# A change to a kernel

A Trainium2 kernel in raw Bass. Each change is traced through the code before it is run; then its result is given, and at the end why.

## The inputs

From the reference program:

~~~python
D_MODEL = 1024
BATCH = 1
SEQ = 1024
DEPTH = 2
DEC_BATCH = 8
DEC_SEQ = 1
PAST_LEN = 2048
PAGE_SIZE = 128
N_A = DEPTH // 2
N_B = DEPTH - N_A
GLA_HEADS = 4
GLA_DK = D_MODEL // 2 // GLA_HEADS
GLA_DV = (3 * D_MODEL // 4) // GLA_HEADS
GLA_QK = GLA_HEADS * GLA_DK
GLA_V = GLA_HEADS * GLA_DV
GLA_RANK = 16
GLA_TAU = 16.0
GLA_CHUNK = 64
HEAD_DIM = 64
DIL_KV_HEADS = 4
DIL_PAIRS = ((128, 1), (512, 4), (2048, 16))
N_GROUPS = len(DIL_PAIRS)
WIN_MAX = max(w for w, _ in DIL_PAIRS)
B_Q = N_GROUPS * DIL_KV_HEADS * HEAD_DIM
B_KV = DIL_KV_HEADS * HEAD_DIM
MEM_TOKENS = 256
MEM_HEADS = 4
MEM_Q = MEM_HEADS * HEAD_DIM
A_SPLITS = [GLA_QK, 2 * GLA_QK, 2 * GLA_QK + GLA_V, 2 * GLA_QK + 2 * GLA_V,
            2 * GLA_QK + 2 * GLA_V + GLA_RANK]
A_IN = 2 * GLA_QK + 2 * GLA_V + GLA_RANK + MEM_Q
A_OUT = GLA_V + MEM_Q
B_IN = B_Q + MEM_Q
B_OUT = B_KV + MEM_Q
D_FF = -(-8 * D_MODEL // (3 * 256)) * 256
ROPE_THETA = 10000.0
EPS = 1e-6
def setup_inputs(seed: int = 0) -> dict:
    key = jax.random.key(seed)
    ks = iter(jax.random.split(key, 32))
    def nrm(shape, scale):
        return jax.random.normal(next(ks), shape, jnp.float32) * scale
    def gain(shape):
        return 1.0 + nrm(shape, 0.05)
    win_rows = min(WIN_MAX, PAST_LEN)
    return {
        "x_prompt": nrm((BATCH, SEQ, D_MODEL), 1.0),
        "x_sample": nrm((DEC_BATCH, DEC_SEQ, D_MODEL), 1.0),
        "state_gla": nrm((N_A, DEC_BATCH, GLA_HEADS, GLA_DK, GLA_DV), 0.5),
        "cache_win_k": nrm((DEC_BATCH, win_rows, DIL_KV_HEADS, HEAD_DIM), 1.0),
        "cache_win_v": nrm((DEC_BATCH, win_rows, DIL_KV_HEADS, HEAD_DIM), 1.0),
        "cache_mem_k": nrm((DEPTH, DEC_BATCH, MEM_TOKENS, MEM_HEADS, HEAD_DIM), 1.0),
        "cache_mem_v": nrm((DEPTH, DEC_BATCH, MEM_TOKENS, MEM_HEADS, HEAD_DIM), 1.0),
        "mem_prompt": nrm((BATCH, MEM_TOKENS, D_MODEL), 1.0),
        "norm1": gain((DEPTH, D_MODEL)),
        "norm2": gain((DEPTH, D_MODEL)),
        "a_w_in": nrm((N_A, D_MODEL, A_IN), D_MODEL ** -0.5),
        "a_w_gate2": nrm((N_A, GLA_RANK, GLA_QK), GLA_RANK ** -0.5),
        "a_b_gate": nrm((N_A, GLA_QK), 0.1),
        "a_g_onorm": gain((N_A, GLA_DV)),
        "a_w_out": nrm((N_A, A_OUT, D_MODEL), A_OUT ** -0.5),
        "kv_norm": gain((D_MODEL,)),
        "w_kv": nrm((D_MODEL, 2 * B_KV), D_MODEL ** -0.5),
        "g_k": gain((HEAD_DIM,)),
        "b_w_in": nrm((N_B, D_MODEL, B_IN), D_MODEL ** -0.5),
        "b_g_q": gain((N_B, HEAD_DIM)),
        "b_w_out": nrm((N_B, B_OUT, D_MODEL), B_OUT ** -0.5),
        "mem_norm": gain((DEPTH, D_MODEL)),
        "w_mem_kv": nrm((DEPTH, D_MODEL, 2 * MEM_Q), D_MODEL ** -0.5),
        "g_mem_q": gain((DEPTH, HEAD_DIM)),
        "g_mem_k": gain((DEPTH, HEAD_DIM)),
        "w_ffn_gu": nrm((DEPTH, D_MODEL, 2 * D_FF), D_MODEL ** -0.5),
        "w_ffn_down": nrm((DEPTH, D_FF, D_MODEL), D_FF ** -0.5),
    }
def setup_inputs(seed=0):
    import zlib
    import numpy as np
    out = dict(_drawn_inputs(seed))
    spreads = {}
    factors = {'b_g_q': 8.0, 'g_mem_q': 8.0}
    for name, (base, spread) in spreads.items():
        noise = np.random.default_rng([zlib.crc32(name.encode()), seed]).standard_normal(out[name].shape)
        drawn = base * np.exp(spread * noise) if base else spread * noise
        out[name] = __import__('jax').numpy.asarray(drawn.astype(out[name].dtype))
    for name, factor in factors.items():
        out[name] = (out[name] * factor).astype(out[name].dtype)
    return out
~~~

## The kernel

This version passes the check below. Parts that the changes do not touch are left out, as marked.

~~~python
from contextlib import ExitStack
import numpy as np
import concourse.bass as bass
from concourse import mybir
F32 = mybir.dt.float32
F32R = mybir.dt.float32r
BF16 = mybir.dt.bfloat16
U8 = mybir.dt.uint8
ACT = mybir.ActivationFunctionType
ALU = mybir.AluOpType
AX = mybir.AxisListType
P = 128
D = 1024
KT = D // P
SEQ, NB = 1024, 8
T = SEQ + NB
CH = T // 3
NCH = 3
MEM = 256
HD = 64
H = 4
DV = 192
NBLK = SEQ // P
# ... lines 24 to 26 left out
WSLOT = 3
NSTAGE = 5
NWIN = 129
GROUPS = ((P, 1), (512, 4), (2048, 16))
# ... lines 31 to 104 left out
    before = {0: blk - 1 if blk >= 1 else None, 1: blk - 4 if blk >= 4 else None, 2: None}[g]
# ... lines 106 to 112 left out
def trunk_program(nc, x_d, mem_d, w_d, gu_d, dn_d, cst_d, lvl_d, tri_d, gain_d, gate2_d, rope_d, state_d,
# ... lines 114 to 116 left out
    with ctx:
        def at(name, shape, offset, dt=F32):
            return nc.alloc_sbuf_tensor_at(name, shape, dt, offset=offset)
# ... lines 120 to 123 left out
        ROW = T * 4
        O_W = 16512
# ... lines 126 to 128 left out
        O_X = O_W + 36864
        x_hi = at("x_hi", [P, KT, T], O_X, F32R)
        x_lo = at("x_lo", [P, KT, T], O_X + KT * ROW, F32R)
        O_H = O_X + 2 * KT * ROW
# ... lines 133 to 145 left out
        O_L = O_C + 18144
# ... lines 147 to 156 left out
        O_V = O_L + 8 * ROW
        mq_a = at("mq_a", [P, 2, T], O_H)
# ... lines 159 to 218 left out
        g_sum = at("g_sum", [P, GT * P], O_X + 62112)
        z_hl = [at("z_hl0", [P, 2, 1024], O_L + 42144, F32R), at("z_hl1", [P, 2, 1024], O_L + 12384, F32R)]
        d_raw = at("d_raw", [P, 2, 4 * GT * P], O_W)
        T_AT = (O_W + 12288, O_W + 24672) + tuple(O_X + 192 + 12384 * i for i in range(5)) + (O_L, O_L + 34016)
        t_in = [at(f"t_in{i}", [P, GT, 2, HT], o, F32R) for i, o in enumerate(T_AT)]
        a_smp = at("a_smp", [P, H, NB], O_H + 5 * ROW + 9216)
# ... lines 225 to 233 stand in the diff
        O_S = O_H + 5 * ROW + 10400
        o_junk = at("o_junk", [P, DV], O_S)
        o_st = at("o_st", [P, 2, H], O_S + 768)
        g_smp = at("g_smp", [P, 6, NB], O_S + 832)
        sel8 = at("sel8", [NB, P], O_S + 1056)
        o_ss = at("o_ss", [P, 2, NBLK], O_S + 1568)
        O_WS = O_W + 12288
        st_ring = [at("st_ring0", [P, NB, DV], O_X + 28736), at("st_ring1", [P, NB, DV], O_WS + 8224)]
        k_one = at("k_one", [P, H, 2, P], O_WS)
        q_one = at("q_one", [P, H, 2, P], O_WS + 20480)
        v_one = at("v_one", [P, H * DV], O_H + 5 * ROW)
        zt = at("zt", [P, T], O_X + 8128)
        gate_bufs = [(at("z_0", [P, T], O_H + 5 * ROW + 5120)[:], at("zt_0", [P, T], O_C + 12608)[:])] + [(z, zt[:]) for z in (ring[:, 0], ring[:, 1], at("z_3", [P, T], O_WS + 4096)[:])]
        cks = [at("ck_a", [P, 2, NB, MEM], O_X + 20480), at("ck_b", [P, 2, NB, MEM], O_H)]
        cvs = [[at("cv_a0", [P, NB, MEM], O_X + 49216), at("cv_a1", [P, NB, MEM], O_WS + 8192)],
               [at("cv_b0", [P, NB, MEM], O_H + 16384), at("cv_b1", [P, NB, MEM], O_H)]]
        q_blks = [at("q_blk_a", [P, 2, NB, 32], O_WS + 20480), at("q_blk_b", [P, 2, NB, 32], O_C + 4416)]
        p_blks = [at("p_blk_a", [P, 2, NB, 32], O_WS + 22528), at("p_blk_b", [P, 2, NB, 32], O_C + 8512)]
        dps = [at("dp_a", [P, MEM], O_X + 47168), at("dp_b", [P, MEM], O_C + 3104)]
        dst4s = [at("dst4_a", [P, 4], O_S + 1024), at("dst4_b", [P, 4], O_H + 32768)]
        banks = [bank(i) for i in range(8)]
        mem_bk = banks[7][:, 0:MEM]
        g_spill = nc.dram_tensor("g_spill", [P, 6, T], F32, kind="Internal").ap()
# ... lines 257 to 275 left out
        s_spill = [sem("gate_spilled0"), sem("gate_spilled1")]
# ... lines 277 to 280 left out
        s_z, s_zb, s_zt, s_la, s_as = (sem("gla_" + n) for n in (
            "gates", "gates_kept", "gate_terms", "log_decays", "sample_decays"))
        s_df, s_ex, s_mu, s_ss, s_cp, s_sz, s_kt, s_kv, s_st, s_go, s_fsum = (sem("gla_" + n) for n in (
            "log_totals", "decays", "decayed", "level_scores", "scores_kept", "scores_cleared", "keys_kept", "updates", "states", "outs", "or_ffn_weight_sums"))
        s_gst, s_sin, s_sout = sem("gla_state_written"), sem("sample_states_landed"), sem("sample_states_written")
        s_prep, s_sx, s_sxk, s_su, s_sn, s_so, s_sst, s_sy = (sem("sample_" + n) for n in (
            "operands_made", "operands_turned", "operands_kept", "updates", "states", "outs", "outs_normed", "outs_gated"))
        s_tlo, s_dhi = sem("ffn_blocks_low"), sem("ffn_down_hi")
        s_gland, s_gsmp, s_orm, s_osc, s_otp, s_y, s_chi, s_clo = (sem(n) for n in (
            "gate_landed", "sample_gates_landed", "out_rstds", "out_normed", "outs_turned", "outs_gated", "mix_hi", "mix_split"))
        s_rope, s_rsw, s_rc, s_rs_ = (sem("rope_" + n) for n in ("landed", "swapped", "cos", "sin_and_sum"))
# ... lines 292 to 301 left out
        s_tst1, s_tl6, s_tl7, s_tl8 = sem("blocks_stored1"), sem("blocks_landed6"), sem("blocks_landed7"), sem("blocks_landed8")
        s_cache = sem("cache_landed")
        s_sc, s_mx, s_nb, s_pe, s_ra, s_pn, s_pt, s_ptk, s_po, s_pok = (sem("mem_" + n) for n in (
            "scores", "max", "bias", "exps", "sums_inverted", "probs", "probs_turned", "probs_kept", "outs", "outs_kept"))
        s_qz, s_qb, s_dsc, s_dnb, s_dpe, s_dra, s_dpn, s_dpt, s_dptk, s_dpo, s_dpok = (sem("step_mem_" + n) for n in (
            "cleared", "queries", "scores", "bias", "exps", "sums_inverted", "probs", "probs_turned", "probs_kept", "outs", "outs_kept"))
        s_fp, FP0 = s_kv, NBLK * H
        s_fu, FU0 = s_st, NBLK * H
        s_fhi, FHI0 = s_ex, H
        s_flo, FLO0 = s_df, 7 * H
        s_traw, TRAW0 = s_la, H
        s_thi, THI0 = s_as, H
        TLO0 = DHI0 = 0
        s_dlo, DLO0 = s_su, 2 * H
        s_tst, TST0 = [s_gst, s_tst1], [16 * H, 0]
        s_tl, TL0 = [s_sin, s_sout, s_spill[0], s_spill[1], s_gland, s_gsmp, s_tl6, s_tl7, s_tl8], [64, 64, 48, 48, 128, 16, 0, 0, 0]
        s_hs, HS0 = s_x, 16
        s_fw, FW0 = [s_mem[0], s_mem[1], s_gate2, s_lvl], 16
        FWN = (JFF + 8, JFF + 8, JFF, JFF)
        NORM_A1, NORM_A2, NORM_KV, NORM_B2 = (1 + 3 * i for i in range(4))
        SQ_A1, SQ_KV = 1, 4
        W_BY_ACT = 11
# ... lines 324 to 372 left out
        NLEV = 7
# ... lines 374 to 379 left out
        for hh in range(H):
# ... lines 381 to 389 left out
        GLA_KEPT = {}
# ... lines 391 to 395 left out
        GLA_MULT = {("gate", 0): 1}
        QA_AT = (5, 3, 3)
        for hh in range(H):
            for l in range(NLEV):
                for half in range(2):
                    GLA_MULT[(hh, l), half] = len(GLA_MULT) + 1
                if hh + 1 < H and l == QA_AT[hh]:
                    GLA_MULT["gate", hh + 1] = len(GLA_MULT) + 1
        def scored(unit, half):
            return 2 * GLA_ORDER.index(unit) + half + 1
        def score_bank(unit, half):
            if unit == ("diag", 0):
                return banks[7 if half else 3]
            k = GLA_SLOT[unit] + (half if isinstance(unit[0], str) else 0)
            return banks[k % 4]
        def score_free(unit, half):
            k = GLA_SLOT[unit] + (half if isinstance(unit[0], str) else 0)
            if k < 4:
# ... lines 414 to 419 stand in the diff
            return ets[hh][:, SEQ - (SEQ >> (l - 1)):SEQ - (SEQ >> l)]
        A_CHI, A_CLO = 6, 4
        SP_ROWS, SP_KEYS_CLEAR, SP_KEYS, SP_QUERIES_CLEAR, SP_QUERIES = 1, 2, 4, 5, 7
# ... lines 423 to 459 left out
        def _(sp):
# ... lines 461 to 479 left out
            x_in(2)
            load_groups(2, U_AOUT // WSLOT + 1)
            load_unit(U_AOUT + 2)
            def gates_in(hh):
                half = slice(HD * (hh % 2), HD * (hh % 2) + HD)
                rows = g_rows[hh // 3]
                sp.dma_start(rows[:, 0], g_spill[:, hh]).then_inc(s_gland, 16)
                sp.dma_start(rows[half, 1], g_spill[half, 4 + hh // 2]).then_inc(s_gland, 16)
            sp.wait_ge(s_wused, U_AIN + NA_IN)
            sp.dma_start(cks[0][:], cmk_d[0]).then_inc(s_cache, 16)
            for kt in range(2):
                sp.dma_start(cvs[0][kt][:], cmv_d[0, :, kt]).then_inc(s_cache, 16)
            sp.wait_ge(s_dpok, 1)
            sp.dma_start(st_ring[0][:], state_d[0]).then_inc(s_sin, 16)
            sp.dma_start(st_ring[1][:], state_d[1]).then_inc(s_sin, 16)
            sp.wait_ge(s_spill[0], 48)
            sp.wait_ge(s_spill[1], 48)
            sp.dma_start(g_smp[:], g_spill[:, :, SEQ:T]).then_inc(s_gsmp, 16)
            gates_in(0)
            sp.wait_ge(s_y, 2)
            gates_in(1)
            sp.wait_ge(s_sn, 8)
            sp.dma_start(sstate_d[0], st_ring[0][:]).then_inc(s_sout, 16)
            sp.wait_ge(s_so, 1)
            sp.wait_ge(s_sout, 16)
# ... lines 505 to 510 stand in the diff
            sp.wait_ge(s_sout, 32)
            sp.wait_ge(s_sin, 48)
# ... lines 513 to 520 stand in the diff
            for u in range(U_AOUT + 3, U_KV):
                load_unit(u)
            def ffn_loads(L, u_old):
# ... lines 524 to 549 left out
                def blocks_load(g, i):
# ... lines 551 to 553 left out
                    sp.dma_start(t_in[slot][:].rearrange("p k a t -> p k (a t)").bitcast(F32), t_d[L][GT * g:GT * g + GT, i].rearrange("k p a t -> p k (a t)")).then_inc(s_tl[slot], 16)
# ... lines 555 to 598 left out
        def _(pool):
            def split(s, landed, made, used):
                pool.wait_ge(s_w[s], landed)
# ... lines 602 to 620 left out
            def log_totals(hh):
                pool.wait_ge(s_la, hh + 1)
                for l in range(1, NLEV + 1):
                    low = (totals(hh, l - 1) if l >= 2 else gate_bufs[hh][0][:, 0:SEQ]).rearrange("p (n h) -> p n h", h=2)
                    if l >= 2:
                        pool.wait_ge(s_df, NLEV * hh + l - 1)
# ... lines 627 to 727 left out
            def scaled(t):
# ... lines 729 to 731 left out
                rows = w_raw[:, u % WSLOT].rearrange("p (k m) -> p k m", k=KT)
# ... lines 733 to 757 left out
        def _(pe):
# ... lines 759 to 855 left out
            def gate_products(hh):
                if hh == 0:
                    pe.wait_ge(s_gate2, 16)
                    pe.wait_ge(s_pok, NBLK)
                    pe.wait_ge(s_ptk, 2 * NBLK)
                elif hh == 1:
                    pe.wait_ge(s_zb, 3)
                else:
                    pe.wait_ge(s_sxk, SK_VALUES if hh == 2 else SK_KEYS)
                for c in range(NCH):
                    pe.matmul(banks[(3 if hh == 0 else 4) + c][:, 0:CH], gate2[:, hh * P:(hh + 1) * P], glr[:, chunk(c)],
                              start=True, stop=True).then_inc(s_z, 1)
# ... lines 868 to 911 left out
            def mem_samples(L, part):
                bk, ck, cv, q_blk, p_blk, dp = mem_bk, cks[L], cvs[L], q_blks[L], p_blks[L], dps[L]
                if part == 0:
                    pe.wait_ge(s_qb, 4 * L + 4)
                    pe.wait_ge(s_cache, 48 if L == 0 else 80)
                    pe.wait_ge(s_cp, GLA_KEPT[("diag", 0), 1])
                    for m in range(2):
                        for t in range(2):
                            for j in range(4):
                                mm = pe.matmul(bk[32 * j:32 * j + 32], q_blk[:, t, 2 * j + m], ck[:, t, 2 * j + m],
                                               start=(m + t == 0), stop=(m + t == 2))
                    mm.then_inc(s_dsc, 1)
                if part == 1:
                    pe.wait_ge(s_dpn, 2 * L + 1)
                    for kt in range(2):
                        mm = pe.transpose(bk[:, kt * P:(kt + 1) * P], dp[:, kt * P:(kt + 1) * P], ident)
                    mm.then_inc(s_dpt, 1)
                if part == 2:
                    pe.wait_ge(s_dptk, 2 * L + 2)
                    pe.wait_ge(s_cache, 48 * (L + 1))
                    for m in range(2):
                        for kt in range(2):
                            for j in range(4):
                                mm = pe.matmul(bk[32 * j:32 * j + 32], p_blk[:, kt, 2 * j + m], cv[kt][:, 2 * j + m],
                                               start=(m + kt == 0), stop=(m + kt == 2))
                    mm.then_inc(s_dpo, 1)
                if part == 3:
                    pe.wait_ge(s_dpn, 2 * L + 2)
                    for t in range(2):
                        mm = pe.matmul(bk[:, t * NB:(t + 1) * NB], dp[:, t * P:(t + 1) * P], smp_col, start=True, stop=True)
                    mm.then_inc(s_dpo, 1)
            def level_scores(hh, l):
# ... lines 944 to 946 left out
                for half in range(2):
                    pe.wait_ge(s_mu, GLA_MULT[(hh, l - 1), half] if l else GLA_MULT["gate", hh])
# ... lines 949 to 953 left out
            def keys_turned(hh):
                unit = ("turn", hh)
                for half in range(2):
                    for free, value in score_free(unit, half):
                        pe.wait_ge(free, value)
                    pe.wait_ge(s_mu, GLA_MULT[(hh, NLEV - 1), half])
                    for j in range(4):
                        b = 4 * half + j
                        mm = pe.transpose(score_bank(unit, half)[:, j * P:(j + 1) * P], k_a[:, hh, b * P:(b + 1) * P], ident)
                    mm.then_inc(s_ss, 1)
            def state_updates(hh, half):
                if half == 0:
# ... lines 966 to 979 stand in the diff
            def outs(hh, half):
                if half == 0:
                    pe.wait_ge(s_cp, GLA_KEPT[(hh, NLEV - 1), 1])
                pe.wait_ge(s_st, NBLK * hh + 4 * (half + 1))
                for b in range(4 * half, 4 * half + 4):
                    out = banks[4 + b // 2][:, (b % 2) * DV:(b % 2 + 1) * DV]
                    mm = pe.matmul(out, s_accs[hh][:, b], v_tok[:, b, hh * DV:(hh + 1) * DV], start=True, stop=(b == 0))
                    if b >= 1:
                        mm = pe.matmul(out, q_a[:, hh, b * P:(b + 1) * P], st[:, b - 1], start=False, stop=True)
                mm.then_inc(s_go, 1)
            def outs_turned(hh, half):
                rows = slice(HD * (hh % 2), HD * (hh % 2) + HD)
                o_tok = o_toks[hh // 3]
# ... lines 993 to 1009 left out
                    mm = pe.transpose(banks[4 + i // 4][:, (i % 4) * P:(i % 4 + 1) * P], k_wide[:, i // 2, i % 2], ident)
                mm.then_inc(s_sx, 1)
            def sample_updates(r, half):
# ... lines 1013 to 1018 stand in the diff
                    for m in range(2):
                        rows = slice(32 * j, 32 * j + 32)
                        bk = banks[j if r == H - 1 else 4 + j]
                        mm = pe.matmul(bk[:, m * DV:(m + 1) * DV], k_one[rows, r, m], v_one[rows, r * DV:(r + 1) * DV], start=True, stop=True)
                mm.then_inc(s_su, 1)
# ... lines 1024 to 1030 stand in the diff
                                       start=(m == 0), stop=(m == 1))
                mm.then_inc(s_so, 1)
            pe.wait_ge(s_ev, 8 + 3 * NA_IN - 1)
            pe.wait_ge(s_zb, 3)
            for hh in range(H):
                for l in range(NLEV + 1):
# ... lines 1037 to 1053 stand in the diff
                            sample_outs(hh - 2)
                        if l in (2, 3):
# ... lines 1056 to 1063 stand in the diff
            for half in range(2):
                state_updates(H - 1, half)
            for half in range(2):
                sample_updates(H - 1, half)
# ... lines 1068 to 1072 left out
            pe.wait_ge(s_sst, 4 * H)
# ... lines 1074 to 1106 left out
            def swiglu(L, norm, next_norm):
# ... lines 1108 to 1122 left out
                def pair(j, f, first=False):
# ... lines 1124 to 1133 left out
                    for s, (bk, opens, xh, xl) in enumerate(operands):
# ... lines 1135 to 1137 left out
                        for p in range(2):
                            if opens:
# ... lines 1140 to 1142 left out
                                elif first:
                                    pe.wait_ge(s_hid, N_HID * L + (1, 3, 5, 2, 4, 6, 0, 0)[bk + p] if bk < 6 else N_HID * L + 6)
# ... lines 1145 to 1364 left out
            def key_scores(pair, w):
# ... lines 1366 to 1374 left out
                for x in range(2):
                    bk = banks[2 * (i % 2) + x]
# ... lines 1377 to 1383 left out
            def value_products(pair, w):
# ... lines 1385 to 1394 left out
                for x in range(2):
                    for m, blk in enumerate(qs):
# ... lines 1397 to 1404 left out
                        bk = banks[4 + 2 * x + blk // 4]
# ... lines 1406 to 1426 left out
        def _(act):
# ... lines 1428 to 1518 left out
            def mem_samples(L, part):
                bk, dp, dst4, p_blk = mem_bk, dps[L], dst4s[L], p_blks[L]
                if part == 0:
                    act.wait_ge(s_dnb, 2 * L + 2)
                    nc.scalar.activation(dp[:], bk, ACT.Exp, scale=HD ** -0.5, bias=dst4[:, 1:2], accum_out=dst4[:, 2:3]).then_inc(s_dpe, 1)
                if part == 1:
                    act.wait_ge(s_dpt, L + 1)
                    for kt in range(2):
                        nc.scalar.activation(own_blocks(p_blk[:, kt], 2 * NB * 32), own_columns(bk[:, kt * P:(kt + 1) * P]), ACT.Copy).then_inc(s_dptk, 1)
            def gates(hh, part):
                z, temp = gate_bufs[hh]
                for c in range(NCH if part == 0 else 0):
                    act.wait_ge(s_z, 3 * hh + c + 1)
                    if hh == 0 and c == 0:
                        act.wait_ge(s_pt, NBLK)
                        act.wait_ge(s_po, NBLK)
                    elif hh in (1, 2) and c == 0:
                        act.wait_ge(s_spill[hh - 1], 48)
                    nc.scalar.activation(z[:, chunk(c)], banks[(3 if hh == 0 else 4) + c][:, 0:CH], ACT.Identity,
                                         bias=gain[:, G_BIAS + hh:G_BIAS + hh + 1]).then_inc(s_zb, 1)
                if part == 1 and hh >= 2:
                    act.wait_ge(s_la, hh)
                if part == 1:
                    act.wait_ge(s_zb, 3 * hh + 3)
                    nc.scalar.activation(temp, z, ACT.Abs).then_inc(s_zt, 1)
                    act.wait_ge(s_zt, 3 * hh + 1)
                    nc.scalar.activation(temp, temp, ACT.Exp, scale=-1.0).then_inc(s_zt, 1)
                if part == 2:
                    act.wait_ge(s_zt, 3 * hh + 2)
                    nc.scalar.activation(temp, temp, ACT.Ln, bias=1.0).then_inc(s_zt, 1)
            def decays(hh):
                act.wait_ge(s_df, NLEV * (hh + 1))
                nc.scalar.activation(totals(hh, 0), gate_bufs[hh][0][:, 0:SEQ], ACT.Exp, scale=1.0 / TAU)
                nc.scalar.activation(ets[hh][:], ets[hh][:], ACT.Exp, scale=1.0 / TAU).then_inc(s_ex, 1)
            def sample_queries():
                act.wait_ge(s_qz, 2)
                for t in range(2):
                    for par in range(2):
                        blk = q_blks[0][halves_of[par], t]
                        diag = bass.AP(blk.tensor, blk.offset + 2 * t + par, [[2 * NB * 32, HD], [36, NB]])
                        nc.scalar.activation(diag, mq_a[halves_of[par], t, SEQ:T], ACT.Copy).then_inc(s_qb, 1)
            def sample_decay(hh):
                act.wait_ge(s_la, hh + 1)
                nc.scalar.activation(a_smp[:, hh], gate_bufs[hh][0][:, SEQ:T], ACT.Exp, scale=1.0 / TAU).then_inc(s_as, 1)
            for n, (t, c) in enumerate(STEPS_A):
                rows, scale = P, 1.0
# ... lines 1565 to 1568 left out
                elif t in A_V or t in A_G:
# ... lines 1570 to 1573 left out
                    if c == 0 and i >= 8:
                        act.wait_ge(s_spill[i % 2], 16 * (i // 2 - 3))
                elif t in A_R:
                    dst, rows = glr[:, chunk(c)], 16
# ... lines 1578 to 1584 left out
                nc.scalar.activation(dst, banks[n % 3][0:rows, 0:CH], ACT.Silu if t in A_G else ACT.Copy, scale=scale).then_inc(s_ev, 1)
# ... lines 1586 to 1605 left out
                if 1 <= n - GATE_STEP <= 3:
                    gates(0, n - GATE_STEP - 1)
                if n == GATE_STEP + 6:
                    sample_decay(0)
                if n == 3 * NA_IN - 3:
                    decays(0)
                if t in A_G and c == NCH - 1:
                    act.wait_ge(s_ev, 8 + 3 * (t + 1))
                    i = t - A_V[0]
                    act.dma_start(g_spill[:, t - A_G[0]], ring[:, i % 2]).then_inc(s_spill[i % 2], 16)
            act.wait_ge(s_wused, U_AIN + NA_IN)
            act.wait_ge(s_ev, 8 + 3 * NA_IN)
            nc.scalar.preload_act_table_set("natural_log_exp_and_others")
# ... lines 1619 to 1624 stand in the diff
            def outs_normed(hh, half):
                ss, rs = (o_ss[:, i, 4 * half:4 * half + 4] for i in range(2))
                k = 3 * (2 * hh + half)
                act.wait_ge(s_go, 2 * hh + half + 1)
                if hh >= 1 and hh < H - 1:
                    act.wait_ge(s_otp, 2 * (hh - 1) + half + 1)
                def out(b):
                    return banks[4 + 2 * half + b // 2][:, (b % 2) * DV:(b % 2 + 1) * DV]
                for b in range(4):
                    op = nc.scalar.activation(o_toks[hh // 3][:, 4 * half + b], out(b), ACT.Square, accum_out=ss[:, b:b + 1])
                op.then_inc(s_orm, 1)
                act.wait_ge(s_orm, k + 1)
                nc.scalar.activation(rs, ss, ACT.Ln, scale=1.0 / DV, bias=EPS).then_inc(s_orm, 1)
                act.wait_ge(s_orm, k + 2)
                nc.scalar.activation(rs, rs, ACT.Exp, scale=-0.5).then_inc(s_orm, 1)
                act.wait_ge(s_orm, k + 3)
                for b in range(4):
# ... lines 1642 to 1648 stand in the diff
                nc.scalar.activation(o_st[:, 1, r:r + 1], o_st[:, 0, r:r + 1], ACT.Ln, scale=1.0 / DV, bias=EPS).then_inc(s_sst, 1)
                act.wait_ge(s_sst, 4 * r + 2)
                nc.scalar.activation(o_st[:, 1, r:r + 1], o_st[:, 1, r:r + 1], ACT.Exp, scale=-0.5).then_inc(s_sst, 1)
                act.wait_ge(s_sst, 4 * r + 3)
                nc.scalar.activation(v_one[:, r * DV:(r + 1) * DV], out, ACT.Copy, scale=o_st[:, 1, r:r + 1]).then_inc(s_sst, 1)
# ... lines 1654 to 1683 stand in the diff
                        if l == 0 and hh >= 2:
                            sample_kept(hh - 2)
                        if l in (2, 3):
                            outs_normed(hh - 1, l - 2)
                        if l == 3:
                            act.wait_ge(s_st, NBLK * hh)
                            act.dma_start(gstate_d[hh - 1], st[:, NBLK - 1]).then_inc(s_gst, 16)
# ... lines 1691 to 1697 stand in the diff
            def mix_hi(rows, cols, src):
                return nc.scalar.activation(x_hi[:, rows, cols], src, ACT.Copy)
            prompt = slice(0, SEQ)
# ... lines 1701 to 1704 left out
            act.wait_ge(s_sout, 48)
            mix_hi(slice(6, 8), slice(0, T), mq_a[:]).then_inc(s_chi, 1)
            act.wait_ge(s_st, NBLK * H)
            act.dma_start(gstate_d[H - 1], st[:, NBLK - 1]).then_inc(s_gst, 16)
# ... lines 1709 to 1719 left out
            act.wait_ge(s_cp, len(GLA_KEPT))
# ... lines 1721 to 1759 left out
            def swiglu(L):
# ... lines 1761 to 1792 left out
                def silus(j, odd, k0, bk, f, half, product_s=None):
                    for p in range(2):
# ... lines 1795 to 1798 left out
                        nc.scalar.activation(hid_j[odd][:, f, quarter(half, p)], banks[bk + p][:, 0:BT], ACT.Silu).then_inc(s_sil, 1)
# ... lines 1800 to 2025 left out
        def _(dve):
# ... lines 2027 to 2110 left out
            def log_decays(hh):
                z, temp = gate_bufs[hh]
                dve.wait_ge(s_zt, 3 * hh + 3)
                nc.vector.scalar_tensor_tensor(out=z, in0=z, scalar=0.0, in1=temp, op0=ALU.min, op1=ALU.subtract).then_inc(s_la, 1)
            for n in range(3 * NA_IN):
# ... lines 2116 to 2128 left out
                if n in MEM_TURN:
                    i = MEM_TURN.index(n)
                    dve.wait_ge(s_mvT, i + 1)
                    nc.vector.tensor_copy(mv_t[:, i // 2, i % 2], banks[3 + i % 2][:, 0:MEM]).then_inc(s_mvt, 1)
# ... lines 2133 to 2142 left out
            def mem_samples(L, mq, part):
                bk, q_blk, p_blk, dp, dst4 = mem_bk, q_blks[L], p_blks[L], dps[L], dst4s[L]
                if part == 0:
                    nc.vector.memset(q_blk[:], 0.0).then_inc(s_qz, 1)
                    nc.vector.memset(p_blk[:], 0.0).then_inc(s_qz, 1)
                    dve.wait_ge(s_qz, 2 * L + 2)
                    for t in range(2):
                        for par in range(2):
                            blk = q_blk[halves_of[par], t]
                            diag = bass.AP(blk.tensor, blk.offset + 2 * t + par, [[2 * NB * 32, HD], [36, NB]])
                            nc.vector.tensor_copy(diag, mq[halves_of[par], t, SEQ:T]).then_inc(s_qb, 1)
                if part == 1:
                    dve.wait_ge(s_dsc, L + 1)
                    nc.vector.tensor_reduce(dst4[:, 0:1], bk, AX.X, ALU.max, negate=True).then_inc(s_dnb, 1)
                    dve.wait_ge(s_dnb, 2 * L + 1)
                    nc.vector.tensor_scalar(dst4[:, 1:2], dst4[:, 0:1], HD ** -0.5, None, ALU.mult).then_inc(s_dnb, 1)
                if part == 2:
                    dve.wait_ge(s_dpe, L + 1)
                    nc.vector.reciprocal(dst4[:, 3:4], dst4[:, 2:3]).then_inc(s_dra, 1)
                    dve.wait_ge(s_dra, L + 1)
                    nc.vector.tensor_scalar(dp[:], dp[:], dst4[:, 3:4], None, ALU.mult).then_inc(s_dpn, 1)
                if part == 3:
                    dve.wait_ge(s_dpo, 2 * L + 1)
                    nc.vector.tensor_tensor(dp[:], bk, smp_head.rearrange("p t m -> p (t m)"), ALU.mult).then_inc(s_dpn, 1)
                if part == 4:
                    dve.wait_ge(s_dpo, 2 * L + 2)
                    nc.vector.tensor_copy(mq[:, :, SEQ:T], bk[:, 0:2 * NB].rearrange("p (t b) -> p t b", t=2)).then_inc(s_dpok, 1)
            def gated(hh):
                dve.wait_ge(s_ex, hh + 1)
                dve.wait_ge(s_ss, scored(("diag", hh), 1))
                nc.vector.tensor_tensor(q_a[:, hh, 0:SEQ], q_a[:, hh, 0:SEQ], totals(hh, 0), ALU.mult).then_inc(s_mu, 1)
            def decayed(hh, l, half):
# ... lines 2175 to 2180 left out
                nc.vector.tensor_tensor(qhi, qhi, whole[:, :, 0:1].broadcast_to(list(qhi.shape)), ALU.mult).then_inc(s_mu, 1)
            def keep_diag(hh):
# ... lines 2183 to 2185 left out
                for half in range(2):
                    dve.wait_ge(s_ss, scored(("diag", hh), half))
                    nc.vector.copy_predicated(s_accs[hh][:, 4 * half:4 * half + 4], lvl[:, NLEV:NLEV + 1].broadcast_to([P, 4, P]),
                                              score_bank(("diag", hh), half)[:].rearrange("p (j m) -> p j m", j=4)).then_inc(s_cp, 1)
            def keep(hh, l):
                s = 2 ** l
                dve.wait_ge(s_cp, GLA_KEPT[(hh, l), 1] - 1)
# ... lines 2193 to 2195 left out
                nc.vector.copy_predicated(into, mask, scores).then_inc(s_cp, 1)
            def states(hh, half):
                for b in range(4 * half, 4 * half + 4):
                    dve.wait_ge(s_kv, NBLK * hh + 2 * (b // 2) + 2)
                    up = banks[4 + b // 2][:, (b % 2) * DV:(b % 2 + 1) * DV]
                    if b == 0:
                        if hh >= 1:
                            dve.wait_ge(s_gst, 16 * hh)
                            dve.wait_ge(s_go, 2 * hh)
                        nc.vector.tensor_copy(st[:, 0], up).then_inc(s_st, 1)
                    else:
                        dve.wait_ge(s_st, NBLK * hh + b)
                        nc.vector.scalar_tensor_tensor(out=st[:, b], in0=st[:, b - 1], scalar=totals(hh, NLEV)[:, b:b + 1], in1=up,
                                                       op0=ALU.mult, op1=ALU.add).then_inc(s_st, 1)
            def sample_states(r, half):
                dve.wait_ge(s_su, 2 * r + half + 1)
                dve.wait_ge(s_sin, 16 * max(r + 1, 2))
                dve.wait_ge(s_as, r + 1)
                for b in (2 * half, 2 * half + 4, 2 * half + 1, 2 * half + 5):
                    bk = banks[b % 4 if r == H - 1 else 4 + b % 4]
                    nc.vector.scalar_tensor_tensor(out=st_ring[r % 2][:, b], in0=st_ring[r % 2][:, b], scalar=a_smp[:, r, b:b + 1],
                                                   in1=bk[:, (b // 4) * DV:(b // 4 + 1) * DV], op0=ALU.mult, op1=ALU.add).then_inc(s_sn, 1)
            def outs_gated(hh, half):
                rows = slice(HD * (hh % 2), HD * (hh % 2) + HD)
                cols = slice(512 * half, 512 * half + 512)
                g = g_rows[hh // 3]
                dve.wait_ge(s_gland, 32 * (hh + 1))
                dve.wait_ge(s_otp, 2 * hh + half + 1)
                nc.vector.scalar_tensor_tensor(out=o_a[:, hh, cols], in0=banks[4 + 2 * half][:], scalar=gain[:, G_ON:G_ON + 1],
                                               in1=g[:, 0, cols], op0=ALU.mult, op1=ALU.mult)
                nc.vector.scalar_tensor_tensor(out=o_a[rows, 4 + hh // 2, cols], in0=banks[5 + 2 * half][rows], scalar=gain[rows, G_ON + 1:G_ON + 2],
                                               in1=g[rows, 1, cols], op0=ALU.mult, op1=ALU.mult).then_inc(s_y, 1)
            dve.wait_ge(s_ev, 8 + 3 * (A_K[-1] + 1))
            gated(0)
            for hh in range(H):
# ... lines 2231 to 2236 stand in the diff
                        keep_diag(hh + 1)
# ... lines 2238 to 2254 stand in the diff
                sample_states(H - 1, half)
            def mix_lo(rows, cols, src):
                return nc.vector.tensor_tensor(x_lo[:, rows, cols], src, x_hi[:, rows, cols].bitcast(F32), ALU.subtract)
            prompt = slice(0, SEQ)
            dve.wait_ge(s_chi, 1)
            dve.wait_ge(s_sout, 48)
            mix_lo(slice(0, 3), prompt, o_a[:, 0:3, prompt]).then_inc(s_clo, 1)
            for c in range(NCH):
                cols = slice(c * CH, min((c + 1) * CH, SEQ))
                if c < 2:
                    outs_gated(H - 1, c)
                if c == 0:
                    dve.wait_ge(s_gst, 16 * H)
                if c == 1:
                    dve.wait_ge(s_sx, SX_OUTS)
                    dve.wait_ge(s_gsmp, 16)
                    for rows, bk, g0 in ((slice(0, 4), banks[1], G_ON), (slice(4, 6), banks[2], G_ON + 1)):
                        n = rows.stop - rows.start
                        for j in range(4):
                            op = nc.vector.scalar_tensor_tensor(out=o_a[:, rows, SEQ + j:T:4],
                                                                in0=bk[:, 0:n * P].rearrange("p (n m) -> p n m", n=n)[:, :, 32 * j:32 * j + 2],
                                                                scalar=gain[:, g0:g0 + 1], in1=g_smp[:, rows, j::4], op0=ALU.mult, op1=ALU.mult)
# ... lines 2277 to 2281 left out
                mix_lo(slice(6, 8), chunk(c), mq_a[:, :, chunk(c)]).then_inc(s_clo, 1)
# ... lines 2283 to 2712 left out
    half = i // 64
# ... lines 2714 to 2724 left out
    lvl.append(np.eye(P, dtype=bool))
# ... lines 2726 to 2743 left out
def _ffn_units(gu, down):
    g, u = _tiles(gu[:, :FF]), _tiles(gu[:, FF:])
    d = down.reshape(FF // P, P, KT, P)
    rows = lambda f0, n, m0, m1: d[f0:f0 + n, :, m0:m1].transpose(1, 2, 0, 3).reshape(P, -1)
# ... lines 2748 to 2755 left out
def kernel(x_prompt, x_sample, state_gla, cache_win_k, cache_win_v, cache_mem_k, cache_mem_v, mem_prompt,
# ... lines 2757 to 2787 left out
    rows = [n_past - dil * np.arange(1, win // dil + 1) for win, dil in GROUPS]
# ... lines 2789 to 2807 left out
~~~

## The check

Each version is built for the chip and then run in the instruction-level simulator with its race detector on. The run must end, and the outputs must be finite and agree with the reference within bounds. A version can fail by a data race, a semaphore race, a deadlock, NaN or inf, wrong values, a read of memory that it has not written, or a refusal by the build. The simulator fills memory that was never written with NaN and refuses most reads of bytes that still belong to an earlier tile.

## Change 1, to the kernel above

~~~diff
--- before.py
+++ after.py
@@ -225,9 +225,9 @@
         NTOT = SEQ - NBLK
         decay3 = at("decay3", [P, SEQ], O_X + 34880)
         ets = [at(f"totals{i}", [P, NTOT], o) for i, o in enumerate((O_C + 12608, O_X, O_X + 4064, O_X + 53312))]
-        g_rows = [at("g_rows", [P, 2, T], O_X + 20480), at("g_rows3", [P, 2, T], O_V)]
+        g_rows = [at("g_rows", [P, 2, T], O_X + 20480), at("g_rows3", [P, 2, T], O_H + 3 * ROW)]
         s_accs = [at(f"s_acc{i}", [P, NBLK, P], o) for i, o in enumerate((O_X + 38976, O_X + 12288, O_X + 16384, O_H + 5 * ROW + 5120))]
-        o_toks = [at("o_tok", [P, NBLK, DV], O_X + 43072), at("o_tok3", [P, NBLK, DV], O_H + 3 * ROW)]
+        o_toks = [at("o_tok", [P, NBLK, DV], O_X + 43072), at("o_tok3", [P, NBLK, DV], O_V)]
         k_tok = at("k_tok", [P, NBLK, P], O_X + 49216)
         st = at("st", [P, NBLK, DV], O_X + 57408)
         k_wide = at("k_wide", [P, H, 2, P], O_X + 43072)
@@ -414,6 +414,8 @@
                 return [(s_ev, 8 + 3 * NA_IN)] if k == 2 else [(s_cp, 1)] if k == 3 else []
             before, part = GLA_USER[k - 4]
             return [(s_kt, 2 * before[1] + part + 1) if before[0] == "turn" else (s_cp, GLA_KEPT[before, part])]
+        def sample_bank(r):
+            return banks[0] if r == H - 1 else score_bank((H - 1, NLEV - 2), 1) if r == H - 2 else banks[7]
         def totals(hh, l):
             if l == 0:
                 return decay3[:] if hh == H - 1 else gate_bufs[hh][0][:, 0:SEQ]
@@ -505,6 +507,9 @@
             sp.dma_start(st_ring[0][:], state_d[2]).then_inc(s_sin, 16)
             sp.wait_ge(s_y, 4)
             gates_in(2)
+            sp.wait_ge(s_mu, GLA_MULT[(2, 0), 1])
+            sp.wait_ge(s_as, H)
+            gates_in(3)
             sp.wait_ge(s_sn, 16)
             sp.dma_start(sstate_d[1], st_ring[1][:]).then_inc(s_sout, 16)
             sp.wait_ge(s_so, 2)
@@ -513,8 +518,6 @@
             sp.dma_start(st_ring[1][:], state_d[3]).then_inc(s_sin, 16)
             sp.wait_ge(s_sn, 24)
             sp.dma_start(sstate_d[2], st_ring[0][:]).then_inc(s_sout, 16)
-            sp.wait_ge(s_go, 2 * H)
-            gates_in(3)
             sp.wait_ge(s_sn, 32)
             sp.wait_ge(s_sout, 48)
             sp.dma_start(sstate_d[3], st_ring[1][:]).then_inc(s_sout, 16)
@@ -966,14 +969,15 @@
                     pe.wait_ge(s_kt, 2 * hh + 2)
                     pe.wait_ge(s_zb, 3 * H)
                     if hh == 0:
-                        pe.wait_ge(s_dpok, 1)
                         pe.wait_ge(s_sxk, SK_KEYS)
                     else:
                         pe.wait_ge(s_y, 2 * hh)
+                elif hh == 0:
+                    pe.wait_ge(s_dpok, 1)
                 if hh >= 1:
                     pe.wait_ge(s_sn, 8 * (hh - 1) + 4 * (half + 1))
                 for b in range(4 * half, 4 * half + 4):
-                    if b == 6 and hh >= 1:
+                    if b == 6 and 1 <= hh < H - 1:
                         pe.wait_ge(s_sst, 4 * hh)
                     pe.matmul(banks[4 + b // 2][:, (b % 2) * DV:(b % 2 + 1) * DV], k_tok[:, b], v_tok[:, b, hh * DV:(hh + 1) * DV],
                               start=True, stop=True).then_inc(s_kv, 1)
@@ -1013,6 +1017,7 @@
                 if r == H - 1:
                     pe.wait_ge(s_cp, len(GLA_KEPT))
                     pe.wait_ge(s_kt, 2 * H)
+                    pe.wait_ge(s_sst, 4 * (H - 1))
                 else:
                     pe.wait_ge(s_y, 2 * r + half + 1)
                 for j in range(2 * half, 2 * half + 2):
@@ -1024,7 +1029,9 @@
             def sample_outs(r):
                 pe.wait_ge(s_sn, 8 * (r + 1))
                 pe.wait_ge(s_prep, SP_QUERIES)
-                bk = banks[0 if r == H - 1 else 7]
+                if r == H - 2:
+                    pe.wait_ge(s_cp, GLA_KEPT[(H - 1, NLEV - 2), 1])
+                bk = sample_bank(r)
                 for m in range(2):
                     for j in range(4):
                         mm = pe.matmul(bk[32 * j:32 * j + 32, 0:DV], q_one[:, r, m, 32 * j:32 * j + 32], st_ring[r % 2][:, 4 * m + j],
@@ -1037,17 +1044,21 @@
                     if l < NLEV:
                         level_scores(hh, l)
                     else:
+                        if hh == 0:
+                            mem_samples(0, 2)
                         keys_turned(hh)
                     if hh == 0:
-                        if l in (0, 3, 6):
-                            gate_products({0: 1, 3: 2, 6: 3}[l])
-                        if l == 2:
+                        if l in (0, 2, 4):
+                            gate_products(l // 2 + 1)
+                        if l == 1:
                             sample_values()
-                        if l == 5:
+                        if l == 3:
                             sample_keys()
-                        if l in (2, 4, 5, 6):
-                            mem_samples(0, {2: 0, 4: 1, 5: 2, 6: 3}[l])
+                        if l in (4, 6):
+                            mem_samples(0, l // 2 - 2)
                     else:
+                        if (hh, l) == (1, 0):
+                            mem_samples(0, 3)
                         if l in (0, 1):
                             state_updates(hh - 1, l)
                         if l == 0 and hh >= 2:
@@ -1056,8 +1067,8 @@
                             outs(hh - 1, l - 2)
                         if l in (4, 5):
                             outs_turned(hh - 1, l - 4)
-                        if l in (6, 7):
-                            sample_updates(hh - 1, l - 6)
+                        if l in (5, 6):
+                            sample_updates(hh - 1, l - 5)
                     if l == 1 and hh + 1 < H:
                         diag_scores(hh + 1)
             sample_outs(H - 2)
@@ -1619,6 +1630,8 @@
             def keys_kept(hh):
                 if hh >= 1:
                     act.wait_ge(s_kv, NBLK * hh)
+                else:
+                    act.wait_ge(s_dpo, 1)
                 for b in range(2):
                     act.wait_ge(s_ss, scored(("turn", hh), b))
                     nc.scalar.activation(k_tok[:, 4 * b:4 * b + 4], score_bank(("turn", hh), b)[:].rearrange("p (j m) -> p j m", j=4), ACT.Copy).then_inc(s_kt, 1)
@@ -1642,7 +1655,7 @@
                     op = nc.scalar.activation(o_toks[hh // 3][:, 4 * half + b], out(b), ACT.Copy, scale=rs[:, b:b + 1])
                 op.then_inc(s_osc, 1)
             def sample_kept(r):
-                out = banks[0 if r == H - 1 else 7][:, 0:DV]
+                out = sample_bank(r)[:, 0:DV]
                 act.wait_ge(s_so, r + 1)
                 nc.scalar.activation(o_junk[:], out, ACT.Square, accum_out=o_st[:, 0, r:r + 1]).then_inc(s_sst, 1)
                 act.wait_ge(s_sst, 4 * r + 1)
@@ -1654,30 +1667,34 @@
             for hh in range(H):
                 for l in range(NLEV + 1):
                     if hh == 0:
-                        if l in (0, 1):
-                            gates(1, l)
+                        if l == 0:
+                            gates(1, 0)
                         if l == 1:
+                            gates(1, 1)
                             gates(1, 2)
-                            sample_queries()
-                        if l in (3, 4, 5):
-                            gates(2, l - 3)
-                        if l in (6, 7):
-                            gates(3, l - 6)
-                        if l == 7:
-                            gates(3, 2)
-                        if l == 2:
                             act.wait_ge(s_sx, SX_VALUES)
                             nc.scalar.activation(v_one[:, 0:512], banks[4][:], ACT.Copy).then_inc(s_sxk, 1)
                             nc.scalar.activation(v_one[:, 512:768], banks[5][:, 0:256], ACT.Copy).then_inc(s_sxk, 1)
-                        if l in (3, 4):
-                            mem_samples(0, l - 3)
-                        if l == 5:
+                            sample_queries()
+                        if l == 2:
+                            gates(2, 0)
+                        if l == 3:
                             act.wait_ge(s_sx, SX_KEYS)
                             for i in range(2):
                                 nc.scalar.activation(k_one[:, 2 * i:2 * i + 2].rearrange("p h m d -> p (h m d)"), banks[4 + i][:], ACT.Copy).then_inc(s_sxk, 1)
+                            gates(2, 1)
+                            gates(2, 2)
+                            decays(1)
+                        if l == 4:
+                            gates(3, 0)
+                        if l == 5:
+                            mem_samples(0, 0)
+                            gates(3, 1)
+                            gates(3, 2)
+                        if l == 6:
+                            mem_samples(0, 1)
+                            decays(2)
                             sample_decay(1)
-                        if l in (3, 6):
-                            decays(l // 3)
                     if hh >= 1:
                         if l == 0:
                             keys_kept(hh - 1)
@@ -1691,7 +1708,7 @@
                     if hh == 1:
                         if l in (0, 1):
                             sample_decay(2 + l)
-                        if l == 1:
+                        if l == 4:
                             decays(3)
             keys_kept(H - 1)
             sample_kept(H - 2)
@@ -2231,6 +2248,9 @@
                 for l in range(NLEV):
                     for half in range(2):
                         decayed(hh, l, half)
+                    if hh >= 1 and l == NLEV - 1:
+                        for half in range(2):
+                            sample_states(hh - 1, half)
                     if (hh, l) == (0, 0):
                         keep_diag(0)
                     if l == 2 and hh + 1 < H:
@@ -2238,17 +2258,18 @@
                     keep(hh, l)
                     if hh + 1 < H and l == QA_AT[hh]:
                         gated(hh + 1)
-                    if hh == 0 and l in (2, 3, 5, 6):
-                        mem_samples(0, mq_a, {2: 1, 3: 2, 5: 3, 6: 4}[l])
-                    if (hh, l) in ((0, 2), (0, 5), (1, 0)):
-                        log_decays({2: 1, 5: 2, 0: 3}[l])
+                    if hh == 0 and l in (4, 5):
+                        mem_samples(0, mq_a, l - 3)
+                    if (hh, l) == (1, 0):
+                        mem_samples(0, mq_a, 4)
+                    if hh == 0 and l in (2, 4, 6):
+                        log_decays(l // 2)
                     if hh >= 1 and l in (0, 1):
                         states(hh - 1, l)
-                    if hh >= 1 and l in (5, 6):
-                        outs_gated(hh - 1, l - 5)
-                if hh >= 1:
-                    for half in range(2):
-                        sample_states(hh - 1, half)
+                    if hh >= 1 and l in (4, 5):
+                        outs_gated(hh - 1, l - 4)
+                if hh == 0:
+                    mem_samples(0, mq_a, 3)
             for half in range(2):
                 states(H - 1, half)
             for half in range(2):
~~~

### Trace

1. Hunks in order.
- Buffers: `g_rows3` moves from `O_V` to `O_H + 3 * ROW`. `o_tok3` moves the other way.
- New `sample_bank(r)`: bank 0 for r=3, a score bank for r=2, bank 7 otherwise.
- SP: `gates_in(3)` is issued right after `gates_in(2)`, behind waits on `s_mu` and `s_as`. Its old `s_go` wait goes.
- PE `state_updates`: the `s_dpok` wait moves to half 1, and the `s_sst` wait is limited to hh 1 and 2.
- PE `sample_updates(3)` gains an `s_sst` wait, and `sample_outs(2)` gains an `s_cp` wait.
- PE schedule: `gate_products(1..3)` at l = 0, 2, 4 (was 0, 3, 6); memory parts 0, 1, 2, 3 at l = 4, 6, 7 and (1,0) (was 2, 4, 5, 6); `sample_updates` one level earlier.
- ACT: `keys_kept(0)` waits on `s_dpo`; `sample_kept` uses `sample_bank`; gates, decays and memory parts are rescheduled.
- DVE: memory parts, `log_decays`, `outs_gated` and `sample_states` are rescheduled.

2. Sizes of the swap. T = 1032, so ROW = 4128 bytes. `g_rows3` is 2*1032*4 = 8256 bytes and ends exactly at `O_H + 5 * ROW`, where `v_one` starts. `o_tok3` is 8*192*4 = 6144 bytes, inside the old 8256 at `O_V`. Placement closes against the printed neighbours. Part of what else lives at these two offsets is in left-out lines, so no conflict is claimed there.

3. Does the new PE order deadlock in hh=0? `gate_products(1)` needs `s_zb` 3. `gate_products(2)` needs the values kept, which ACT does at l=1. `gate_products(3)` needs the keys kept, which ACT does at l=3 after PE `sample_keys()` at l=3. ACT `gates(2, 1)` waits `s_la` 2, from DVE `log_decays(1)` at l=2, which needs `s_zt` 6 from ACT l=1. ACT `gates(3, 1)` at l=5 waits `s_la` 3, from DVE l=4, which needs `s_zt` 9 from ACT l=3. No cycle appears.

4. Memory chain: PE part 0 (l=4), DVE part 1 (l=4), ACT part 0 (l=5), DVE part 2 (l=5), PE part 1 (l=6), ACT part 1 (l=6), PE part 2 (l=7), DVE part 3 (end of hh=0), PE part 3 at (1,0), DVE part 4 at (1,0). Then half 1 of `state_updates(0, ...)` waits `s_dpok` 1 before it writes banks 6 and 7. Half 0 touches banks 4 and 5 only, and bank 7 holds the memory result. This closes without a cycle.

5. `keys_kept(0)` writes `k_tok` at O_X+49216, the same start as `cv_a0`. The new `act.wait_ge(s_dpo, 1)` holds it until PE part 2 has read `cv_a0`. That closes for `k_tok`. It raises a question: which other buffers share bytes with the sample caches, now that part 2 comes later than the gates?

6. `cv_a1` is `[P, NB, MEM]` at `O_WS + 8192`: 8192 bytes, [O_WS+8192, O_WS+16384). `z_3` is `[P, T]` at `O_WS + 4096`: 4128 bytes, [O_WS+4096, O_WS+8224). They share 32 bytes, [O_WS+8192, O_WS+8224). These are `z_3[:, 1024:1032]` and `cv_a1[:, 0, 0:8]`.

7. What ordered them before? Part 2, the reader of `cv[kt]`, stood at PE l=5. `gate_products(3)` stood at l=6, behind it on the same queue, and matmuls complete in program order by the Trainium skill's tensor engine page. ACT `gates(3, 0)` waits `s_z` up to 12, so its write of `z_3` followed the last read of `cv_a1`. It also followed the PE's wait `s_cache` 48.

8. Now: `if l in (0, 2, 4): gate_products(l // 2 + 1)` issues product 3 at l=4, textually before `mem_samples(0, 0)` at l=4. The first PE wait on `s_cache` 48 is inside that part 0. So `s_z` 12 carries no knowledge that the cache has landed. ACT at l=4 runs `gates(3, 0)`; its third activation (c=2, columns 688:1032) writes the shared 32 bytes. Printed ACT waits up to there are `s_z`, `s_spill`, `s_la`, `s_zt`, `s_sx`, `s_qz` and `s_df`, none on `s_cache`. SP issued `sp.dma_start(cvs[0][kt][:], ...)` on `s_wused` alone, so this DMA write and the ACT write are unordered in the printed lines.

9. The read side. PE part 2 now stands at l=7 and reads `cv[1][:, 0]`, partly overwritten if the ACT write lands after the DMA. DVE also runs `log_decays(3)` at hh=0, l=6 (`log_decays(l // 2)`): `out=z, in0=z` rewrites all of `z_3` in place, the shared bytes included. It waits `s_zt` 12 only. PE part 2 waits `s_dptk` 2 and `s_cache` 48, neither made by this DVE instruction, and the DVE wait on `s_dpo` comes later, in part 3. So the DVE write and the PE read of the same bytes also have no order.

10. Could an unseen wait close it? The DVE call follows `decayed(0, 6, half)`, which waits on level scores issued at PE l=6, before part 2 at l=7. Those scores cannot imply part 2 is done. The body of `log_decays` is printed in full. The hazard stands.

11. A second shared range: `ets[3]` at O_X+53312, 1016*4 = 4064 bytes, lies inside `cv_a0` [O_X+49216, O_X+57408). Pool `log_totals(3)` waits for `s_la` 4, now raised at hh=0 l=6 instead of (1,0). Part of that function is left out, so this remains a suspicion only.

12. `s_gland`. `gates_in(2)` takes the count from 64 to 96 by two DMAs and `gates_in(3)` from 96 to 128. The waits between them are `s_mu` at (2,0) and `s_as` 4; neither implies 96 was reached. DVE `outs_gated(2, 0)` waits `s_gland` 96, which increments of the later DMAs can help meet. The Trainium skill's DMA page warns of exactly this: two DMAs in flight on one semaphore, completion not FIFO per issuer. Before, `gates_in(3)` waited `s_go` 8, and `outs(3)` needs `s_y` 6, which implies 96. This is a real semaphore race, but at hh=2.

13. `o_tok3` at `O_V`: if `v_tok` lies there, half 0 writes bytes 0 to 3071 after `s_go` 7, and `outs(3, 1)` reads blocks 4 to 7. The base of `v_tok` is left out, so nothing is charged here.

14. Weighing. The earliest fault is in hh=0: the `z_3` tail against `cv_a1`, unordered between DMA and ACT and again between DVE and PE. Wrong memory-attention values could follow from it, but the unordered accesses come first under a race detector. The `s_gland` race is met later. The forecast is a data race.

Verdict before the run: it fails with a data race (chance of passing: 3 in 100).

### Result

The version failed with a data race.

~~~text
RaceCondition: Single-core race (core 0)
WRITE(z_3_180) without proper synchronization with prior op WRITE(cv_a1_184) that updates cache_landed to 48, but this WRITE only waited on cache_landed >= 0. The prior op is SDMA packets on HWDGE queue of SP (qSPDynamicHW) engines 0,1,2,3,4,5,6,7,8,9,10,11,12,13,14,15 (#40 on engine 0).
Prior Instruction I-251 :  SP DMACopy out=[dt.float32@cv_a1_184_set:[[2048, 128], [1, 2048]]] in=[dt.float32@in_cmv_set+2048:[[4096, 128], [1, 2048]]] queue=qSPDynamicHW mode=Copy oob_is_err=True cce_op=AluOpType.bypass single_packet=False ant_dge_precooked=True  update:S[cache_landed]+=16
Current Instruction I-15327 : ACT Activation wait:S[gla_gates]>=12 out=[dt.float32@z_3_180_set+688:[[1032, 128], [1, 344]]] in=[dt.float32@bank6_set:[[512, 128], [1, 344]], dt.float32@gain_56_set+67:[[68, 128], [1, 1]], 1, 0] func=ActivationFunctionType.Identity  update:S[gla_gates_kept]++1
~~~

## Trying a fix

Steps 6 and 8 found it: I-15327 (`z_3` from column 688, `gla_gates` 12) overwrites 32 bytes of `cv_a1` that I-251 (`cache_landed` to 48) lands unordered. Separating the bytes cures it; steps 11 and 12 (`ets[3]`, likely, and `s_gland`) are mended too.

~~~diff
--- before.py
+++ after.py
@@ -246,5 +246,5 @@
         gate_bufs = [(at("z_0", [P, T], O_H + 5 * ROW + 5120)[:], at("zt_0", [P, T], O_C + 12608)[:])] + [(z, zt[:]) for z in (ring[:, 0], ring[:, 1], at("z_3", [P, T], O_WS + 4096)[:])]
         cks = [at("ck_a", [P, 2, NB, MEM], O_X + 20480), at("ck_b", [P, 2, NB, MEM], O_H)]
-        cvs = [[at("cv_a0", [P, NB, MEM], O_X + 49216), at("cv_a1", [P, NB, MEM], O_WS + 8192)],
+        cvs = [[at("cv_a0", [P, NB, MEM], O_X + 49216), at("cv_a1", [P, NB, MEM], O_WS + 8224)],
                [at("cv_b0", [P, NB, MEM], O_H + 16384), at("cv_b1", [P, NB, MEM], O_H)]]
         q_blks = [at("q_blk_a", [P, 2, NB, 32], O_WS + 20480), at("q_blk_b", [P, 2, NB, 32], O_C + 4416)]
@@ -510,4 +510,5 @@
             sp.wait_ge(s_mu, GLA_MULT[(2, 0), 1])
             sp.wait_ge(s_as, H)
+            sp.wait_ge(s_gland, 96)
             gates_in(3)
             sp.wait_ge(s_sn, 16)
@@ -2263,5 +2264,6 @@
                     if (hh, l) == (1, 0):
                         mem_samples(0, mq_a, 4)
-                    if hh == 0 and l in (2, 4, 6):
+                        log_decays(3)
+                    if hh == 0 and l in (2, 4):
                         log_decays(l // 2)
                     if hh >= 1 and l in (0, 1):
~~~

`cv_a1` now covers `O_WS + 8224` to `O_WS + 16416`, past `z_3` and below `q_blk_a`; a left-out tensor there is a small risk. `log_decays(3)` now follows the wait on `s_dpo` 2, so `ets[3]` follows the reads of `cv_a0`. The 96 wait orders the increments of `gates_in(3)`. No printed cycle results. Hidden Pool waits and the swapped `g_rows3` and `o_tok3` remain the main risks, so a pass is likely but not certain. Chance of passing: 77 in 100.

The patched version passed the check.

The pass, with the patched version not run on a chip, bears out the move of `cv_a1`, which cures the fault by removing the shared bytes. None of the three edits, the wait on `s_gland` and the later `log_decays(3)` included, was tested alone. The latter rests on left-out Pool lines and gives up the change's early slot.

## Why change 1 failed

In the kernel before the change, `gate_products(3)` came after memory part 2 on the PE queue, so ACT's wait for the products also implied a landed cache and a finished read.

The rule, that unsynchronised access to the same memory is a real hazard, is in the Trainium skill's architecture page. On a chip either writer may land last, spoiling the sample gates or the cached values.

The trace in hindsight. The forecast was right. Steps 6 to 8 decided it, naming the shared bytes and the write and load that the message reports.

Step 8 is false in "Printed ACT waits up to there are `s_z`, `s_spill`, `s_la`, `s_zt`, `s_sx`, `s_qz` and `s_df`": printed waits on `s_ev`, `s_wused`, `s_pt` and `s_po` also precede. None is on `s_cache`, so the finding holds.

Step 9's DVE and PE pair shares the cause and goes with the move. Step 12's `s_gland` race was not reached before the patch; its wait runs in loop trip hh=3. The patched version lacks it: SP waits for 96 before `gates_in(3)`, so the later increments follow those that the wait counts.

Steps 10, 11 and 13 leaned on left-out lines. The patched version's pass shows no simulator race at the range of step 13. It does not settle step 11, because `log_decays(3)` was moved as well.

To carry over. When a change reorders work on a queue, list every buffer read or written behind the semaphores that the work raises, compute the byte ends, and check whether any overlap was ordered only by the old order of the queue.
